# A change to a kernel

A Trainium2 kernel in Tile. Each change is traced through the code before it is run; then its result is given, and at the end why.

## The inputs

From the reference program:

~~~python
D_MODEL = 2048
BATCH = 1
SEQ = 256
DEPTH = 1
GRID_W = 64
CTX_LEN = 256
EPS = 1e-6
M_HEADS = 8
M_HEAD_DIM = 128
M_WIDTH = M_HEADS * M_HEAD_DIM
M_CHUNK = 128
CONV_K = 5
F_BIAS_LO = 3.0
F_BIAS_HI = 6.0
A_HEADS = 8
A_HALF_DIM = 64
A_V_DIM = 2 * A_HALF_DIM
A_WIDTH = A_HEADS * A_V_DIM
Q_BLOCK = 128
ROPE_BASE = 10000.0
P_HEADS = 8
N_KEYS = 128
N_EXPERTS = N_KEYS * N_KEYS
P_KEY_DIM = 256
P_TOPK = 16
TOKEN_BLOCK = 128
IN_SIZES = (M_WIDTH, M_WIDTH, M_WIDTH, M_WIDTH, 4 * M_HEADS, A_WIDTH, A_WIDTH, A_WIDTH, D_MODEL, D_MODEL)
P_IN = sum(IN_SIZES)
GATE_OFFSET = 4 * M_WIDTH
kernel_name = 'hybrid_mlstm_diffattn_peer_dit_layer'
_drawn_inputs = setup_inputs
def setup_inputs(seed: int = 0) -> dict:
    key = jax.random.key(seed)
    ks = jax.random.split(key, 24)
    f32 = jnp.float32
    D = D_MODEL
    def nrm(k, shape, scale):
        return jax.random.normal(k, shape, f32) * scale
    f_bias = np.zeros((P_IN,), np.float32)
    f_lin = np.linspace(F_BIAS_LO, F_BIAS_HI, M_HEADS, dtype=np.float32)
    f_bias[GATE_OFFSET + M_HEADS:GATE_OFFSET + 2 * M_HEADS] = f_lin
    f_bias[GATE_OFFSET + 3 * M_HEADS:GATE_OFFSET + 4 * M_HEADS] = f_lin
    return {
        'x': nrm(ks[0], (BATCH, SEQ, D), 1.0),
        'c': nrm(ks[1], (BATCH, D), 1.0),
        'ctx': nrm(ks[2], (BATCH, CTX_LEN, D), 1.0),
        'c_ctx': nrm(ks[3], (D,), 1.0),
        'w_mod': nrm(ks[4], (DEPTH, D, 6 * D), 0.5 * D ** -0.5),
        'b_mod': nrm(ks[5], (DEPTH, 6 * D), 0.02),
        'norm1_w': 1.0 + nrm(ks[6], (DEPTH, D), 0.02),
        'w_in': nrm(ks[7], (DEPTH, D, P_IN), D ** -0.5),
        'b_in': nrm(ks[8], (DEPTH, P_IN), 0.02) + jnp.asarray(f_bias),
        'conv_w': nrm(ks[9], (DEPTH, CONV_K, 2 * M_WIDTH), CONV_K ** -0.5),
        'conv_b': nrm(ks[10], (DEPTH, 2 * M_WIDTH), 0.02),
        'm_norm_w': 1.0 + nrm(ks[11], (DEPTH, M_HEADS, M_HEAD_DIM), 0.02),
        'lambdas': nrm(ks[12], (DEPTH, 4, A_HALF_DIM), 0.1),
        'a_norm_w': 1.0 + nrm(ks[13], (DEPTH, A_V_DIM), 0.02),
        'w_pa': nrm(ks[14], (DEPTH, M_WIDTH, D), M_WIDTH ** -0.5),
        'w_pb': nrm(ks[15], (DEPTH, A_WIDTH, D), A_WIDTH ** -0.5),
        'w_out': nrm(ks[16], (DEPTH, D, D), D ** -0.5),
        'norm2_w': 1.0 + nrm(ks[17], (DEPTH, D), 0.02),
        'w_pq': nrm(ks[18], (DEPTH, D, P_HEADS * P_KEY_DIM), D ** -0.5),
        'sub_keys': nrm(ks[19], (DEPTH, P_HEADS, 2, N_KEYS, P_KEY_DIM // 2), (P_KEY_DIM // 2) ** -0.5),
        'expert_u': nrm(ks[20], (DEPTH, N_EXPERTS, D), D ** -0.5),
        'expert_v': nrm(ks[21], (DEPTH, N_EXPERTS, D), (P_HEADS * P_TOPK) ** -0.5),
        'final_norm_w': 1.0 + nrm(ks[22], (D,), 0.02),
    }
def setup_inputs(seed=0):
    import zlib
    import numpy as np
    out = dict(_drawn_inputs(seed))
    spreads = {}
    factors = {'b_mod': 3.341,
     'norm1_w': 8.0,
     'conv_b': 30.315,
     'm_norm_w': 8.0,
     'lambdas': 7.283,
     'a_norm_w': 8.0,
     'norm2_w': 8.0,
     'w_pq': 3.797,
     'sub_keys': 3.756,
     'expert_u': 4.238,
     'expert_v': 3.782,
     'final_norm_w': 7.997}
    for name, (base, spread) in spreads.items():
        noise = np.random.default_rng([zlib.crc32(name.encode()), seed]).standard_normal(out[name].shape)
        drawn = base * np.exp(spread * noise) if base else spread * noise
        out[name] = jnp.asarray(drawn.astype(out[name].dtype))
    for name, factor in factors.items():
        out[name] = (out[name] * factor).astype(out[name].dtype)
    return out
~~~

## The kernel

This version passes the check below. Parts that the changes do not touch are left out, as marked.

~~~python
import math
from contextlib import ExitStack
import numpy as np
import concourse.bass as bass
import concourse.tile as tile
from concourse import mybir
import concourse._compat as _compat
def _quiet(msg, *args, **kwargs):
    pass
_compat.warn_once_per_call_stack = _quiet
_compat.log.warn_once_per_call_stack = _quiet
F32 = mybir.dt.float32
# ... lines 13 to 15 left out
U32 = mybir.dt.uint32
AF = mybir.ActivationFunctionType
OP = mybir.AluOpType
AX = mybir.AxisListType
PSUM = bass.MemoryType.PSUM
DRAM = bass.MemoryType.DRAM
P = 128
D = 2048
T = 256
KT = D // P
HEADS = 8
EPS = 1e-6
LAM_INIT = 0.8 - 0.6 * math.exp(-0.3 * 0)
M_SCALE = 128 ** -0.5
A_SCALE = 64 ** -0.5
NEG = -3.4028235e38
OFF = {"qm": 0, "km": 1024, "vm": 2048, "zm": 3072, "gm": 4096, "qa": 4128, "ka": 5152,
       "va": 6176, "ga": 7200, "gb": 9248}
COLS = {"qm": 1024, "km": 1024, "vm": 1024, "zm": 1024, "qa": 1024, "ka": 1024, "va": 1024,
# ... lines 35 to 40 stand in the diff
N_BLOCKS = sum(CAPS)
NOWHERE = N_BLOCKS * P
N_EXPERTS = P * P
LIST_ORDER = [(0, 0), (0, 1)] + [b for i in range(31) for b in ((0, i + 2), (1, i), (2, i))] + [
    (0, 33), (1, 31), (0, 34), (2, 31), (1, 32), (2, 32)]
def build(tc, a, dump=None):
    nc = tc.nc
    mm = nc.tensor.matmul
    dump = dump or {}
    def show(name, t, *i):
        if name in dump:
            nc.sync.dma_start(dump[name][i] if i else dump[name], t)
    cst = tc.alloc_tile_pool(name="cst", bufs=1)
    dr = tc.alloc_tile_pool(name="dr", bufs=1, space=DRAM)
    def col(shape, name, src=None, dt=F32):
        t = cst.tile(shape, dt, name=name)
        if src is not None:
            nc.gpsimd.dma_start(t, src)
        return t
    def load(src, pool, bufs, queue=nc.sync):
        r = pool.tile([P, 1024], F32, name="raw", tag="raw", bufs=bufs)
        queue.dma_start(r, src)
        return r
    rings = []
    def stage(src, ring=None):
        if ring is None:
            ring = rings.pop(0)
            rings.append(ring)
        pool, bufs = ring
        r = load(src, pool, bufs[0])
        h = pool.tile([P, 1024], F32R, name="hi", tag="hi", bufs=bufs[1])
        nc.scalar.copy(h, r)
        l = pool.tile([P, 1024], F32R, name="lo", tag="lo", bufs=bufs[2])
# ... lines 74 to 81 stand in the diff
                yield a["w_pb" if kp < 4 else "w_pa"][blk, kp % 4]
        for n in ("w_out", "w_pq"):
            for i in range(32):
                yield a[n][i // 8, i % 8]
        for i in range(2 * P):
            yield a["expert_u"][i // 2, i % 2]
        for i in range(N_LIST, P):
            for hf_ in range(2):
                yield a["expert_v"][i * P:(i + 1) * P, hf_ * 1024:(hf_ + 1) * 1024]
    ahead = []
    todo = pieces()
    look = [1]
    def take():
        while len(ahead) < look[0]:
            src = next(todo, None)
            ahead.append(None if src is None else stage(src))
        return ahead.pop(0)
    def row_to_all(dst, src, n):
        nc.gpsimd.dma_start(dst, bass.AP(tensor=src.tensor, offset=src.offset, ap=[[0, P], [1, n]]))
    def b3(t, n):
        return t.unsqueeze(2).to_broadcast([P, t.shape[1], n])
    ctc = col([P, 2, KT], "ctc")
    nc.sync.dma_start(ctc, a["c_cols"])
    ident = col([P, P], "ident")
# ... lines 106 to 112 stand in the diff
    nc.vector.memset(mhalf, -0.5)
    sf = col([P, KT, 2], "sf")
    mod2 = col([P, 2, KT], "mod2")
    iota = col([P, P], "iota")
    bic = col([P, 64], "bic")
# ... lines 118 to 123 stand in the diff
    def rstd(pool, ss, n, w, name):
        v = pool.tile([P, w], F32, name=name + "v", bufs=1)
        nc.vector.tensor_scalar(v, ss, 1.0 / n, EPS, op0=OP.mult, op1=OP.add)
        r = pool.tile([P, w], F32, name=name, bufs=1)
        nc.gpsimd.tensor_tensor(r, v, mhalf[:, :w], op=OP.pow)
        return r
    psA = tc.alloc_tile_pool(name="psA", bufs=4, space=PSUM)
    psM = tc.alloc_tile_pool(name="psM", bufs=4, space=PSUM)
    def acc_tile():
        return psA.tile([P, 512], F32, name="acc", tag="acc")
    def m_tile():
        return psM.tile([P, 512], F32, name="m", tag="m")
    gco = tc.alloc_tile_pool(name="gco", bufs=1, side="right")
    acol = gco.tile([P, 2, 40], F32, name="acol")
    ecol = gco.tile([P, 2, 40], F32, name="ecol")
    wcol = gco.tile([P, 2, 40], F32, name="wcol")
    mcol = gco.tile([P, 40], F32, name="mcol")
    mrow = gco.tile([40, T], F32, name="mrow")
    def brow_tile(row, blk):
        b = gco.tile([P, 512], F32, name="brow", tag="brow", bufs=2)
        row_to_all(b, a["b_in_rows"][row, blk * 512:(blk + 1) * 512], 512)
        return b
# ... lines 146 to 158 left out
    def step(q):
        while q:
# ... lines 161 to 165 left out
    def pump(rate, ahead=2, beside=0):
        for i, (q, r) in enumerate(((front, ahead), (back, rate), (side, beside))):
            credit[i] += r if q else 0
            while credit[i] > 0.99:
                credit[i] -= 1
                step(q)
    def weave(*gs):
        gs = list(gs)
        while gs:
# ... lines 175 to 180 left out
    def drain():
        while front or back:
            step(front)
            step(back)
    def token_part(acc, hl, kp, lhs, first, last):
        for ti in range(len(acc)):
            for k2 in range(2):
                for i, (sa, sb) in enumerate(PASS):
                    mm(acc[ti], lhsT=lhs(sa, ti, 2 * kp + k2), rhs=hl[sb][:, k2 * 512:(k2 + 1) * 512],
                       start=first and k2 == 0 and i == 0, stop=last and k2 == 1 and i == 2)
    def chan_part(acc, hl, kp, rhs, n, first, last):
        for c in range(4):
            for k2 in range(2):
                k = 2 * kp + k2
                for i, (sa, sb) in enumerate(PASS):
                    for g in range(n):
                        w = (c if n == 1 else g) % 2
                        mm(acc[c][:, g * T:(g + 1) * T],
                           lhsT=hl[sb][:, k2 * 512 + c * P:k2 * 512 + (c + 1) * P], rhs=rhs(sa, g, k),
                           start=first and k2 == 0 and i == 0 and w == 0,
                           stop=last and k2 == 1 and i == 2 and w == 1, skip_group_check=True)
    def h_lhs(s, t, k):
# ... lines 203 to 205 left out
        if g is not None:
            next(g)
            front.append(g)
    def token_block(lhs, n, done, *rate):
        acc = [acc_tile() for _ in range(n)]
        for kp in range(8):
            token_part(acc, take(), kp, lhs, kp == 0, kp == 7)
            pump(*rate)
        finish(done, acc)
    def half(acc, c):
        return acc[c // 2][:, (c % 2) * T:(c % 2 + 1) * T]
    def chan_block(nk, rhs, n, done, *rate):
        acc = [acc_tile() for _ in range(2 * n)]
        view = acc if n == 2 else [half(acc, c) for c in range(4)]
        for kp in range(nk):
            chan_part(view, take(), kp, rhs, n, kp == 0, kp == nk - 1)
            pump(*rate)
        finish(done, acc)
    stg = tc.alloc_tile_pool(name="stg", bufs=1)
# ... lines 225 to 236 stand in the diff
    gwp = st.tile([P, KT, 104], F32, name="gwp")
    nc.gpsimd.dma_start(gwp, a["w_gate"])
    gbias = cst.tile([104, 1], F32, name="gbias")
    nc.gpsimd.dma_start(gbias, a["gate_bias"])
    nc.gpsimd.dma_start(iota, a["iota"])
    nc.gpsimd.dma_start(bic, a["b_in_cols"])
    def tokens():
        for i in range(4):
            nc.sync.dma_start(xt[i], (a["x"] if i < 2 else a["ctx"])[(i % 2) * P:(i % 2 + 1) * P, :])
            yield
        for i in range(4):
            ss = st.tile([P, 1], F32, name=f"ss{i}")
            nc.scalar.activation(sq, xt[i], AF.Square, accum_out=ss)
            yield
            rs = rstd(st, ss, D, 1, f"rs{i}")
            nc.vector.tensor_scalar(xt[i], xt[i], rs, None, op0=OP.mult)
            yield
            for j in range(4):
                tp = m_tile()
                for k in range(4):
                    nc.tensor.transpose(tp[:, k * P:(k + 1) * P], xt[i][:, (4 * j + k) * P:(4 * j + k + 1) * P], ident)
                d = xt[i][:, j * 512:(j + 1) * 512]
# ... lines 259 to 270 stand in the diff
            mm(pc[:, 2 * s:2 * s + 2], lhsT=r4[:, s * P:(s + 1) * P], rhs=sel4, start=True, stop=True)
        m = mod1[k]
        for s in range(2):
            nc.vector.tensor_scalar(m[:, s, :], pc[:, 2 * s:2 * s + 2], b1c[:, s, k:k + 1], float(s),
                                    op0=OP.add, op1=OP.add)
        nc.vector.tensor_scalar(m[:, 1, :], m[:, 1, :], nwc[:, 0, k:k + 1], None, op0=OP.mult)
        yield
    def gate_part(k, hf):
        mm(g_ps[0:104, :], lhsT=gwp[:, k, :], rhs=hf, start=k == 0, stop=k == 15)
    hfs = []
    def h_chunk(k):
        mc = mod1[k]
        hf = st.tile([P, 512], F32, name="hf", tag="hf", bufs=2)
        for c in range(2):
            w = slice(c * T, (c + 1) * T)
            nc.scalar.activation(hf[:, w].rearrange("p (i t) -> p i t", i=2), x4[:, 2 * c:2 * c + 2, k * P:(k + 1) * P],
                                 AF.Identity, bias=mc[:, 0, c:c + 1], scale=mc[:, 1, c:c + 1])
        for c in range(2):
            w = slice(c * T, (c + 1) * T)
            nc.vector.tensor_copy(hT(0, c, k), hf[:, w])
            nc.gpsimd.tensor_tensor(hT(1, c, k), hf[:, w], hT(0, c, k).bitcast(F32), op=OP.subtract)
        hfs.append(hf)
        yield
        if k:
            gate_part(k - 1, hfs[k - 1])
        if k == KT - 1:
# ... lines 297 to 308 stand in the diff
            nc.gpsimd.dma_start(s_dram.rearrange("o (k p) -> (o k) p", p=P), crow)
# ... lines 310 to 331 stand in the diff
    stx.release()
    SLOT = HEADS * (P + 1)
    t4 = tc.alloc_tile_pool(name="t4", bufs=10, reuse_waits="tile")
    def slot(name):
        return t4.tile([P, SLOT], F32, name=name, tag="t4")
    def s8(t, n=P):
        return t[:, 0:HEADS * n].rearrange("p (h d) -> p h d", h=HEADS)
    vxc = [slot(f"vxc{i}") for i in range(2)]
    kcx = [slot(f"kcx{i}")[:, 0:1024] for i in range(2)]
    va = [slot(f"va{i}")[:, 0:1024] for i in range(4)]
    vxl = [slot(f"vxl{i}") for i in range(2)]
    vx = [s8(t, P + 1) for t in vxl + vxc]
    mid = tc.alloc_tile_pool(name="mid", bufs=1, reuse_waits="tile")
    cn = mid.tile([P, HEADS, 2, P + 1], F32, name="cn")
    kL = mid.tile([P, HEADS, T], F32, name="kL")
    rope = [mid.tile([P, T], F32, name=n) for n in ("cosT", "sinT")]
    cw = mid.tile([P, 5, 16], F32, name="cw")
    cb = mid.tile([P, 16], F32, name="cb")
    for t, n in ((cw, "conv_w_cols"), (cb, "conv_b_cols"), (rope[0], "cosT"), (rope[1], "sinT")):
        nc.gpsimd.dma_start(t, a[n])
    for t in vx:
        nc.gpsimd.memset(t[:, :, P:P + 1], 1.0)
    def vm_done(blk, b):
        def f(acc):
            for i in range(4):
                nc.vector.tensor_tensor(vx[i][:, 4 * blk:4 * blk + 4, 0:P],
                                        acc[i].rearrange("p (h d) -> p h d", h=4),
                                        b.rearrange("p (h d) -> p h d", h=4), op=OP.add)
        return f
    def va_done(blk):
        b = brow_tile(0, blk)
        def f(acc):
            for i in range(4):
# ... lines 365 to 370 stand in the diff
            part = mp.tile([P, 2, KT], F32, name="part", tag="part", bufs=1)
            bias = mp.tile([P, KT], F32, name="mbias", tag="mbias", bufs=1)
            nc.gpsimd.dma_start(bias, a["bmod_rest"][q])
            for h in range(2):
                cr = mp.tile([P, 1024], F32, name="cr", tag="cr", bufs=1)
                nc.gpsimd.dma_start(cr, s_dram[0:1, h * 1024:(h + 1) * 1024].to_broadcast([P, 1024]))
                for i in range(KT):
                    r = load(a["w_mod2"][q, h, i], mp, bufs, nc.gpsimd)
                    nc.vector.scalar_tensor_tensor(r, r, 1.0, cr, op0=OP.mult, op1=OP.mult,
                                                   accum_out=part[:, h, i:i + 1])
                    yield
            d = mod2[:, q] if q < 2 else bias
            nc.vector.tensor_tensor(part[:, 0], part[:, 0], part[:, 1], op=OP.add)
            nc.vector.tensor_tensor(d, part[:, 0], bias, op=OP.add)
            if q == 1:
                nc.vector.scalar_tensor_tensor(d, d, 1.0, nwc[:, 1], op0=OP.add, op1=OP.mult)
            if q > 1:
                pr = m_tile()
                nc.tensor.transpose(pr[0:KT, 0:P], d, ident)
                row = mp.tile([KT, P], F32, name="grow", tag="grow", bufs=1)
                nc.vector.tensor_copy(row, pr[0:KT, 0:P])
# ... lines 392 to 398 left out
    def gate_rows():
        gi, gf, lf, t1, cum = [t.rearrange("p n t -> p (n t)")[0:40, 0:512] for t in
                               [mp.tile([P, 2, T + 4], F32, name="xp", tag="xp", bufs=4) for _ in range(3)]
                               + [mp.tile([P, 2, T], F32, name="y", tag="y", bufs=2) for _ in range(2)]]
# ... lines 403 to 414 left out
        nc.vector.scalar_tensor_tensor(lf, gf, 0.0, t1, op0=OP.min, op1=OP.subtract)
        nc.vector.memset(cum, 0.0)
        nc.vector.memset(t1, 0.0)
        for c in range(2):
            for d in range(2):
                nc.vector.tensor_tensor_scan(seg(cum, c, d), seg(lf, c, d), seg(t1, c, d), 0.0, op0=OP.add, op1=OP.add)
# ... lines 421 to 424 left out
        nc.vector.tensor_tensor(lf, gi, cum, op=OP.subtract)
        nc.vector.tensor_scalar(t1[:, T:], lf[:, T:], sm[:, 0:1], None, op0=OP.add)
# ... lines 427 to 437 left out
        nc.vector.tensor_tensor(t1[:, 0:T], cum[:, 0:T], mrow, op=OP.add)
# ... lines 439 to 442 left out
        tp = m_tile()
# ... lines 444 to 449 left out
        tp = m_tile()
        mm(tp[:, 0:40], lhsT=ones[0:40, :], rhs=dg, start=True, stop=True)
# ... lines 452 to 454 left out
    pump(1)
# ... lines 456 to 464 left out
    def conv(pool, xp, ch, n, y=None):
        if y is None:
            y = pool.tile([P, n, T], F32, name="y", tag="y", bufs=2)
        nc.vector.tensor_scalar(y, xp[:, :, 0:T], cw[:, 0, ch:ch + 1], cb[:, ch:ch + 1], op0=OP.mult, op1=OP.add)
        for j in range(1, 5):
            nc.vector.scalar_tensor_tensor(y, xp[:, :, j:j + T], cw[:, j, ch:ch + 1], y, op0=OP.mult, op1=OP.add)
        return y
    def km_done(blk):
        def f(acc):
            xps = [conv_in(mp, acc[c], 2, bias_of("km", 4 * blk + c), 4) for c in range(4)]
            yield
            for c in range(4):
# ... lines 477 to 479 left out
                nc.scalar.activation(kL[:, h, :], y[:, 0], AF.Silu)
                nc.scalar.activation(y[:, 1], y[:, 1], AF.Silu)
                yield
                tp = m_tile()
                for s in range(2):
                    nc.tensor.transpose(tp[:, s * P:(s + 1) * P], y[:, 1, s * P:(s + 1) * P], ident)
                for s in range(2):
                    nc.scalar.copy(kcx[s][:, h * P:(h + 1) * P], tp[:, s * P:(s + 1) * P])
# ... lines 488 to 495 left out
    def rope_apply(dst, raw, rot):
# ... lines 497 to 500 left out
        nc.vector.tensor_tensor(dst, raw, rot, op=OP.add)
    def ka_done(blk):
        def f(acc):
# ... lines 504 to 509 left out
            for _ in range(2):
# ... lines 511 to 515 left out
    def ctx_state():
        for h in range(HEADS):
# ... lines 518 to 525 left out
            ps = m_tile()
            for d in range(2):
                for s in range(2):
                    mm(ps[:, d * 129:(d + 1) * 129], lhsT=kcx[s][:, h * P:(h + 1) * P], rhs=wvs[2 * d + s],
                       start=s == 0, stop=s == 1)
            nc.scalar.copy(cn[:, h].rearrange("p a b -> p (a b)"), ps[:, 0:258])
# ... lines 532 to 534 left out
    token_block(h_lhs, 4, vm_done(1, brow_tile(1, 1)), 3)
    for blk in range(2):
        chan_block(8, h_rhs, 2, km_done(blk), (2.2, 1.9)[blk], 1.7)
    token_block(h_lhs, 4, va_done(0), 1.9, 1.7)
    front.append(ctx_state())
    token_block(h_lhs, 4, va_done(1), 2.4, 2)
    drain()
    mp.release()
    kp_ = tc.alloc_tile_pool(name="kp", bufs=1, reuse_waits="tile")
    kA = kp_.tile([P, HEADS, 512], F32, name="kA")
    mp = tc.alloc_tile_pool(name="mq", bufs=1, reuse_waits="tile")
    back.append(mod_rest(mp, (1,), 3))
    for blk in range(2):
# ... lines 548 to 550 left out
    hcp.release()
    at = tc.alloc_tile_pool(name="at", bufs=1, side="right", reuse_waits="tile")
    qp = tc.alloc_tile_pool(name="qp", bufs=1, reuse_waits="tile")
    qA = qp.tile([P, HEADS, T], F32, name="qA")
    qL = qp.tile([P, HEADS, T], F32, name="qL")
    sso = at.tile([P, 16], F32, name="sso")
    def qa_done(blk):
        def f(acc):
            raw = at.tile([P, 4, T], F32, name="qraw", tag="qraw", bufs=1)
            for c in range(4):
                nc.scalar.activation(raw[:, c], half(acc, c), AF.Identity, bias=bias_of("qa", 4 * blk + c))
            rot = swapped(at, raw)
            for _ in range(2):
                yield
            for c in range(0, 4, 2):
                rope_apply(qA[:, 4 * blk + c:4 * blk + c + 2, :], raw[:, c:c + 2], rot[:, c:c + 2])
                yield
        return f
    for blk in range(2):
# ... lines 570 to 575 stand in the diff
    row_to_all(anw, a["a_norm_w"], P)
    nc.vector.tensor_scalar(anw, anw, 1.0 - LAM_INIT, None, op0=OP.mult)
    le = at.tile([P, 4], F32, name="le")
    for i in range(2):
        lp = at.tile([P, 64], F32, name="lp", tag="lp", bufs=1)
        nc.vector.tensor_tensor(lp, lamt[:, i * P:i * P + 64], lamt[:, i * P + 64:(i + 1) * P], op=OP.mult)
        nc.vector.reduce_sum(le[:, i:i + 1], lp, axis=AX.X)
    nc.scalar.activation(le[:, 0:2], le[:, 0:2], AF.Exp)
    nc.vector.tensor_tensor(le[:, 2:3], le[:, 1:2], le[:, 0:1], op=OP.subtract)
    nc.vector.tensor_scalar(le[:, 3:4], le[:, 2:3], -LAM_INIT, None, op0=OP.add)
    nlam = le[:, 3:4]
    def attention():
        its = [(h, qt) for h in range(HEADS) for qt in range(2)]
        live = {}
        parts = {}
        def split(h):
            k2 = at.tile([P, 2, 512], F32R, name="k2", tag=("qraw", "rot")[h % 2], bufs=1)
            q2 = at.tile([P, 2, T], F32R, name="q2", tag="q2", bufs=2)
            klo = at.tile([P, 512], F32R, name="klo", tag="klo", bufs=2)
            qlo = at.tile([P, T], F32R, name="qlo", tag="qlo", bufs=2)
            k, q = kA[:, h, :], qA[:, h, :]
            for m in range(2):
# ... lines 598 to 601 left out
                nc.gpsimd.tensor_tensor(klo[r], k[r], k2[r, m].bitcast(F32), op=OP.subtract)
                nc.gpsimd.tensor_tensor(qlo[r], q[r], q2[r, m].bitcast(F32), op=OP.subtract)
                nc.gpsimd.dma_start(q2[o, m], qlo[r])
            parts[h] = k2, klo, q2
        def scores(i):
# ... lines 607 to 610 left out
            for m in range(2):
                r = slice(m * 64, (m + 1) * 64)
                w = slice(qt * P, (qt + 1) * P)
                ps = m_tile()
                mm(ps, lhsT=q2[:, m, w], rhs=k2[:, m], start=True, stop=False)
                mm(ps, lhsT=q2[r, m, w], rhs=klo[r], start=False, stop=True)
                nc.vector.reduce_max(z[:, m:m + 1], ps, axis=AX.X)
                nc.vector.tensor_scalar(z[:, 2 + m:3 + m], z[:, m:m + 1], -A_SCALE, None, op0=OP.mult)
                p = at.tile([P, 512], F32, name="pr", tag="pr", bufs=4)
                nc.scalar.activation(p, ps, AF.Exp, bias=z[:, 2 + m:3 + m], scale=A_SCALE,
# ... lines 621 to 623 left out
        def mix(i):
# ... lines 625 to 627 left out
            nc.vector.scalar_tensor_tensor(pr[0], pr[0], z[:, 6:7], pr[1], op0=OP.mult, op1=OP.add)
            tp = m_tile()
# ... lines 630 to 632 left out
            nc.scalar.copy(aT, tp)
            live[i] = aT
        def values(i):
            h, qt = its[i]
            aT = live.pop(i)
            ps = m_tile()
            for j in range(4):
                mm(ps[:, 0:P], lhsT=aT[:, j * P:(j + 1) * P], rhs=va[j][:, h * P:(h + 1) * P],
                   start=j == 0, stop=j == 3)
            o = o_all[qt][:, h * P:(h + 1) * P]
            nc.vector.tensor_copy(o, ps[:, 0:P])
# ... lines 644 to 666 left out
    def mlstm():
        hm = [slot(f"hm{i}")[:, 0:1024] for i in range(2)]
        hm_of.extend(hm)
        show("kL", kL)
        show("qL", qL)
        live = {}
        def decay(h):
# ... lines 674 to 677 left out
            qk = m_tile()
            for s in range(2):
                mm(qk[:, s * T:(s + 1) * T], lhsT=kL[:, h, s * P:(s + 1) * P], rhs=qL[:, h, :], start=True, stop=True)
            qs = ml.tile([P, 2, T], F32, name="qs", tag="qs", bufs=2)
            dd = ml.tile([P, 2, 2, T], F32, name="dd", tag="dd", bufs=2)
            for d in range(2):
                g = d * 32 + h
                nc.scalar.activation(qs[:, d], mb[:, d * T:(d + 1) * T], AF.Exp, bias=mcol[:, g:g + 1], scale=-1.0)
                for s in range(2):
                    b = dd[:, d, s, s * P:(s + 1) * P]
                    nc.vector.tensor_scalar(b, mb[:, d * T + s * P:d * T + (s + 1) * P], acol[:, s, g:g + 1], 0.0,
                                            op0=OP.subtract, op1=OP.max)
# ... lines 690 to 706 left out
        def out(h, t):
            qs, dd, _ = live[h]
            nm = m_tile()
            for d in range(2):
                r = nm[:, d * 129:(d + 1) * 129]
                rows = [s for s in range(2) if (s <= t if d == 0 else s >= t)]
                mm(r, lhsT=qs[:, d, t * P:(t + 1) * P], rhs=cn[:, h, d, :], start=True, stop=False)
                for s in rows:
                    mm(r, lhsT=dd[:, d, s, t * P:(t + 1) * P], rhs=vx[s][:, h, :], start=False, stop=s == rows[-1])
# ... lines 716 to 722 left out
            nc.vector.scalar_tensor_tensor(o, nm[:, 129:129 + P], nd[:, 1:2], o, op0=OP.mult, op1=OP.add)
# ... lines 724 to 741 left out
        for t in range(2):
            nc.vector.tensor_tensor(s8(hm[t]), s8(hm[t]), b3(rsm[:, t * 8:(t + 1) * 8], P), op=OP.mult)
            zg = ml.tile([P, 1024], F32, name="zg", tag="dd", bufs=2)
            nc.scalar.activation(zg, zs[t], AF.Sigmoid)
# ... lines 746 to 753 left out
            yield
            for c in range(4):
                h = 4 * blk + c
                conv(at, xps[c], h, 1, qL[:, h:h + 1, :])
                yield
        return f
    def zm_done(blk):
        b = brow_tile(2, blk)
        def f(acc):
            for i in range(2):
                w = slice(blk * 512, (blk + 1) * 512)
                nc.vector.tensor_tensor(zs[i][:, w], acc[i], b, op=OP.add)
        return f
    def gate_done(dst, nm, blk, func):
        def f(acc):
            for c in range(4):
                i = 4 * blk + c
                nc.scalar.activation(dst[blk][:, c, :], half(acc, c), func, bias=bias_of(nm, i))
        return f
# ... lines 773 to 780 stand in the diff
    ssm = ml.tile([P, 16], F32, name="ssm")
    mr = tc.alloc_tile_pool(name="mr", bufs=1, reuse_waits="tile")
    side.append(mod_rest(mr, (3,), bufs=3))
    nc.scalar.activation(qL, qL, AF.Silu)
    back.append(mlstm())
    pump(1)
    ga4 = kA.rearrange("p a b -> p (a b)").rearrange("p (b c t) -> p b c t", b=4, c=4)
    ga = [ga4[:, b] for b in range(4)]
    for blk in range(4):
        chan_block(8, h_rhs, 1, gate_done(ga, "ga", blk, AF.Identity), 1, 2, 0.3)
    drain()
    ml.release()
    gb = [t[:, 4 * i:4 * i + 4, :] for t in (qA, qL) for i in range(2)]
    yx = tc.alloc_tile_pool(name="yx", bufs=1, reuse_waits="tile")
    def y_tile(i):
        if i < 6:
            return t4.tile([P, SLOT], F32R, name=f"yT{i}", tag="t4")[:, 0:1024].rearrange("p (k t) -> p k t", k=4)
        return yx.tile([P, 4, T], F32R, name=f"yT{i}")
    yT = [[[y_tile(4 * i + 2 * s + j) for j in range(2)] for s in range(2)] for i in range(2)]
    def branches():
        for i, src in enumerate((o_all, hm_of)):
            for c in range(0, 8, 2):
                tp = m_tile()
# ... lines 804 to 809 left out
                nc.scalar.copy(hi, tv)
                nc.vector.tensor_tensor(lo, tv, hi.bitcast(F32), op=OP.subtract)
# ... lines 812 to 818 left out
    for blk in range(4):
# ... lines 820 to 823 left out
    mgT = [mg.tile([P, KT, T], F32R, name=f"mgT{s}") for s in range(2)]
    for blk in range(4):
# ... lines 826 to 829 left out
        def pa_done(acc):
            for c in range(4):
# ... lines 832 to 834 left out
                nc.vector.tensor_tensor(g, g, gb[blk][:, c, :], op=OP.add)
                nc.scalar.copy(mgT[0][:, i, :], g)
                nc.vector.tensor_tensor(mgT[1][:, i, :], g, mgT[0][:, i, :].bitcast(F32), op=OP.subtract)
        chan_block(4, lambda s, g, k: yT[0][s][k // 4][:, k % 4, :], 1, pb_done, 0, 2, 0.6)
        chan_block(4, lambda s, g, k: yT[1][s][k // 4][:, k % 4, :], 1, pa_done, 0, 2, 0.6)
    while side:
# ... lines 841 to 844 left out
    h2 = [[h2p.tile([P, T], F32R, name=f"h2{s}_{k}") for k in range(KT)] for s in range(2)]
# ... lines 846 to 852 left out
    x1T = rp.tile([P, KT, T], F32, name="x1T")
    ss2 = rp.tile([P, 2, 5], F32, name="ss2")
    def out_done(blk):
        def f(acc):
            w = slice(blk * 512, (blk + 1) * 512)
            for t in range(2):
# ... lines 859 to 861 left out
                nc.vector.tensor_tensor(x, x, y, op=OP.add)
# ... lines 863 to 866 left out
                tp = m_tile()
                for c in range(4):
                    nc.tensor.transpose(tp[:, c * P:(c + 1) * P], xs[t][:, (4 * blk + c) * P:(4 * blk + c + 1) * P], ident)
                nc.scalar.copy(x1T[:, 4 * blk:4 * blk + 4, t * P:(t + 1) * P], tp.rearrange("p (c t) -> p c t", c=4))
        return f
    for blk in range(4):
        token_block(lambda s, t, k: mgT[s][:, k, t * P:(t + 1) * P], 2,
                    out_done(blk), 0)
    drain()
    rs_all = m_tile()
    nc.vector.reduce_sum(ss2[:, :, 4], ss2[:, :, 0:4], axis=AX.X)
    rs2 = rstd(rp, ss2[:, :, 4], D, 2, "rs2")
    for t in range(2):
        dg = rp.tile([P, P], F32, name=f"dg{t}")
        nc.vector.tensor_scalar(dg, ident, rs2[:, t:t + 1], None, op0=OP.mult)
        mm(rs_all[:, t * P:(t + 1) * P], lhsT=ones, rhs=dg, start=True, stop=True)
    for t in range(2):
        nc.sync.dma_start(x1_dram[t * P:(t + 1) * P, 1536:], xs[t][:, 1536:])
    for k in range(KT):
# ... lines 886 to 888 left out
        nc.vector.scalar_tensor_tensor(h2[1][k], x, mod2[:, 0, k:k + 1], h2[0][k].bitcast(F32),
                                       op0=OP.add, op1=OP.subtract)
# ... lines 891 to 906 left out
    for blk in range(4):
        def q_done(acc):
            for c in range(0, 4, 2):
                i = 4 * blk + c
                nc.scalar.copy(qT[:, i:i + 2, :], acc[c // 2].rearrange("p (a b) -> p a b", a=2))
# ... lines 912 to 915 left out
    psG = tc.alloc_tile_pool(name="psG", bufs=2, space=PSUM)
    psS = tc.alloc_tile_pool(name="psS", bufs=6, space=PSUM)
# ... lines 918 to 924 left out
    def retrieve(t):
        def scores(t, i):
            ps = psG.tile([P, 4, P], F32, name="g", tag="g")
            for ii in range(4):
                mm(ps[:, ii, :], lhsT=qT[:, i + ii, t * P:(t + 1) * P], rhs=skT[:, i + ii, :], start=True, stop=True)
            sc = tk.tile([P, 4, P], F32, name="sc", tag="sc", bufs=2)
            nc.scalar.copy(sc, ps)
# ... lines 932 to 949 left out
        for h in range(HEADS):
            cs = tk.tile([P, 16, 16], F32, name="cs", tag="cs", bufs=2)
            nc.gpsimd.tensor_tensor(cs, b3(tv4[:, h, 0, :], 16),
                                    tv4[:, h, 1, :].unsqueeze(1).to_broadcast([P, 16, 16]), op=OP.add)
# ... lines 954 to 957 left out
        nc.vector.tensor_tensor(e, gv, gv[:, :, 0:1].to_broadcast([P, HEADS, 16]), op=OP.subtract)
# ... lines 959 to 980 left out
        ps = psG.tile([P, 4, P], F32, name="g", tag="g")
        for i, src in enumerate((ii[0], ii[1], e)):
            nc.tensor.transpose(ps[:, i, :], src.rearrange("p h i -> p (h i)"), ident)
            nc.vector.tensor_copy(slots[i][:, t * P:(t + 1) * P], ps[:, i, :])
        yield
    def u_pair(i1, rate):
        ps = psS.tile([P, 2, T], F32, name="s", tag="s")
        for e in range(2):
            for hf_ in range(2):
                hl = take()
                for kk in range(8):
                    k = hf_ * 8 + kk
                    for i, (sa, sb) in enumerate(PASS):
                        mm(ps[:, e, :], lhsT=hl[sb][:, kk * P:(kk + 1) * P], rhs=h2[sa][k],
                           start=k == 0 and i == 0, stop=k == 15 and i == 2)
                pump(rate)
        return ps
# ... lines 998 to 1001 left out
    def gate_map(t):
        for q in range(0, P, 4):
            ps = psG.tile([P, 4, P], F32, name="g", tag="g")
            for i in range(4):
# ... lines 1006 to 1010 left out
                mm(ps[:, i, :], lhsT=o1, rhs=o2, start=True, stop=True)
            nc.scalar.copy(gates[:, :, q:q + 4], ps.rearrange("p t i -> p i t"))
# ... lines 1013 to 1020 left out
    def lists():
        ls = tc.alloc_tile_pool(name="ls", bufs=1, side="right", reuse_waits="tile")
# ... lines 1023 to 1030 left out
        nc.vector.tensor_scalar(t0[:, 0:1], number[:, 0:1], 1.0, None, op0=OP.add)
        nc.vector.tensor_scalar(number, iota[:, 0:N_LIST], float(P), t0[:, 0:1], op0=OP.mult, op1=OP.add)
# ... lines 1033 to 1037 left out
        for c in range(2):
            nc.vector.tensor_tensor(kind[:, 1 + c], uses[:, c], kind[:, 0], op=OP.subtract)
        flat = kind.rearrange("p c i -> p (c i)")
        pre, tot = (psG.tile([P, 4, P], F32, name="g", tag="g").rearrange("p a b -> p (a b)")[:, 0:3 * N_LIST]
                    for _ in range(2))
        mm(pre, lhsT=tri, rhs=flat, start=True, stop=True)
        mm(tot, lhsT=ones, rhs=flat, start=True, stop=True)
# ... lines 1045 to 1049 left out
        for c in range(3):
            nc.vector.tensor_tensor_scan(rank[:, c], tot[:, c * N_LIST:(c + 1) * N_LIST], put[:, c], 0.0,
                                         op0=OP.add, op1=OP.add)
        nc.vector.tensor_tensor(rf, rf, tot, op=OP.subtract)
        nc.vector.tensor_tensor(rf, rf, pre, op=OP.add)
# ... lines 1055 to 1057 left out
        for c in range(3):
            nc.vector.scalar_tensor_tensor(put[:, c], rank[:, c], float(CAPS[c] * P), kind[:, c],
                                           op0=OP.is_lt, op1=OP.mult)
            nc.vector.scalar_tensor_tensor(rank[:, c], rank[:, c], float(BASE[c] * P - NOWHERE), put[:, c],
                                           op0=OP.add, op1=OP.mult)
        nc.vector.tensor_tensor(pf, flat, pf, op=OP.subtract)
        for d, x in ((over, put), (place, rank)):
            nc.vector.tensor_tensor(d, x[:, 0], x[:, 1], op=OP.add)
            nc.vector.tensor_tensor(d, d, x[:, 2], op=OP.add)
        nc.gpsimd.dma_start(over_dram, over)
        yield
        nc.vector.tensor_scalar(place, place, float(NOWHERE), None, op0=OP.add)
        placei = ls.tile([P, 2, N_LIST], I32, name="placei")
        hl = ls.tile([P, 2, N_LIST], F32, name="hl")
# ... lines 1072 to 1074 left out
        nc.vector.tensor_copy(hl, placei)
        yield
        ps = psG.tile([P, 4, P], F32, name="g", tag="g")
        for i in range(N_LIST):
            o1 = gm.tile([P, P], F32, name="o1", tag="o1", bufs=4)
            nc.gpsimd.tensor_scalar(o1, iota, hl[:, 1, i:i + 1], None, op0=OP.is_equal)
            o2 = gm.tile([P, P], F32, name="o2", tag="o2", bufs=4)
            nc.vector.tensor_scalar(o2[:, 0:N_BLOCKS], iota[:, 0:N_BLOCKS], hl[:, 0, i:i + 1], number[:, i:i + 1],
                                    op0=OP.is_equal, op1=OP.mult)
            mm(ps[:, 0, 0:N_BLOCKS], lhsT=o1, rhs=o2[:, 0:N_BLOCKS], start=i == 0, stop=i == N_LIST - 1)
            if i % 4 == 3:
                yield
        mm(ps[:, 1, 0:N_LIST], lhsT=ones, rhs=over, start=True, stop=True)
        nc.vector.reduce_sum(t0[:, 0:1], ps[:, 1, 0:N_LIST], axis=AX.X)
# ... lines 1089 to 1091 left out
        nc.vector.tensor_scalar(e, ps[:, 0, 0:N_BLOCKS], -1.0, None, op0=OP.add)
        nc.vector.tensor_scalar(hole, e, 0.0, float(N_EXPERTS + 1), op0=OP.is_lt, op1=OP.mult)
        nc.vector.tensor_tensor(hole, hole, e, op=OP.add)
# ... lines 1095 to 1099 left out
    def plan():
        yield from retrieve(0)
        for _ in weave(gate_map(0), retrieve(1)):
# ... lines 1103 to 1112 left out
    pump(1)
    for i1 in range(0, P, 2):
        ps = u_pair(i1, 0.9)
        if i1 >= N_LIST:
            nc.scalar.activation(act_tail[:, i1 - N_LIST:i1 - N_LIST + 2, :], ps, AF.Gelu)
            continue
        act = gm.tile([P, 2, T], F32, name="act", tag="act", bufs=2)
        nc.scalar.activation(act, ps, AF.Gelu)
# ... lines 1121 to 1139 left out
    def split(raw):
        h = stg.tile([P, 1024], F32R, name="hi", tag="hi", bufs=3)
        nc.scalar.copy(h, raw)
        l = stg.tile([P, 1024], F32R, name="lo", tag="lo", bufs=3)
        nc.vector.tensor_tensor(l, raw, h.bitcast(F32), op=OP.subtract)
# ... lines 1145 to 1155 left out
    def halves(src, n, name, bufs):
        r = [av.tile([P, n], F32R, name=f"{name}{s}", tag=f"{name}{s}", bufs=bufs) for s in range(2)]
        nc.scalar.copy(r[0], src)
        nc.vector.tensor_tensor(r[1], src, r[0].bitcast(F32), op=OP.subtract)
        return r
    def v_part(hl, ins, t, hf_, first=False, last=False, cs=(0, 1)):
        for i, (sa, sb) in enumerate(PASS):
            for c in cs:
                mm(out_acc[t][hf_ * 2 + c], lhsT=ins[sa], rhs=hl[sb][:, c * 512:(c + 1) * 512],
                   start=first and i == 0, stop=last and i == 2, skip_group_check=True)
    look[0] = 3
    for e in range(P - N_LIST):
        ins = halves(act_tail[:, e, :], T, "d", 2)
        for hf_ in range(2):
            hl = take()
            for t in range(2):
                v_part(hl, [x[:, t * P:(t + 1) * P] for x in ins], t, hf_, first=e == 0)
# ... lines 1173 to 1204 left out
    for n in range(N_LAST):
        raw, ins = next_list(n + 2)
        for hf_ in range(2):
            hl = split(raw[:, hf_ * 1024:(hf_ + 1) * 1024])
            for t in ins:
                v_part(hl, ins[t], t, hf_)
    fn = tc.alloc_tile_pool(name="fn", bufs=1, reuse_waits="tile")
    s4 = fn.tile([P, 2, 5], F32, name="s4")
    def residual(t, c):
# ... lines 1214 to 1217 left out
        nc.vector.tensor_tensor(x, x, y, op=OP.add)
# ... lines 1219 to 1235 left out
    (k0, _), (k1, _), (k2, _) = LIST_ORDER[N_LAST:]
# ... lines 1237 to 1242 left out
    for hf_ in range(2):
        hls = [split(r[:, hf_ * 1024:(hf_ + 1) * 1024]) for r in (r0, r2)]
        for c in range(2):
            for hl, ins, last in zip(hls, (i0, i2), (False, True)):
                v_part(hl, ins[1], 1, hf_, last=last, cs=(c,))
# ... lines 1248 to 1251 left out
    for p in (fn, av, fin, psV, vst, *held, tkr, stg, cst, dr):
        p.release()
def lay_out(inputs):
    g = {k: np.asarray(v) for k, v in inputs.items()}
    f = np.float32
# ... lines 1257 to 1259 left out
    r["c_cols"] = np.stack([g["c"][0], g["c_ctx"]]).reshape(2, KT, P).transpose(2, 0, 1)
    wm = g["w_mod"][0]
    r["w_mod1"] = wm[:, :4096].reshape(4, 4, P, 2, KT, P).transpose(4, 0, 2, 1, 3, 5).reshape(KT, 4, P, 1024)
    wm2 = wm[:, 4096:].reshape(2, 1024, 4, KT, P).transpose(2, 0, 3, 4, 1)
# ... lines 1264 to 1266 left out
    r["bmod_rest"] = bm[[3, 4, 2, 5]].reshape(4, KT, P).transpose(0, 2, 1)
    r["c_row"] = g["c"].reshape(KT, P)
    r["bmod_cols"] = bm[:2].reshape(2, KT, P).transpose(2, 0, 1)
    r["norm_cols"] = np.stack([g["norm1_w"][0], g["norm2_w"][0]]).reshape(2, KT, P).transpose(2, 0, 1)
    w = g["w_in"][0]
    r["w_in"] = np.stack([w[:, OFF[n] + b * 512:OFF[n] + (b + 1) * 512].reshape(8, 2, P, 512).transpose(0, 2, 1, 3)
                          .reshape(8, P, 1024) for n, b in BLOCKS])
    b = g["b_in"][0]
    r["w_gate"] = np.zeros((P, KT, 104), f)
    r["gate_bias"] = np.zeros((104, 1), f)
    for i, at in ((0, 0), (2, 32), (1, 64), (3, 96)):
        c = 4096 + 8 * i
        r["w_gate"][:, :, at:at + 8] = w[:, c:c + 8].reshape(KT, P, 8).transpose(1, 0, 2)
        r["gate_bias"][at:at + 8, 0] = b[c:c + 8]
    r["b_in_rows"] = np.stack([b[OFF[n]:OFF[n] + 1024] for n in ("va", "vm", "zm")])
    r["b_in_cols"] = np.concatenate([b[OFF[n]:OFF[n] + COLS[n]].reshape(-1, P) for n in
                                     ("qm", "km", "qa", "ka", "ga", "gb")]).T
    r["conv_w_cols"] = g["conv_w"][0].reshape(5, 16, P).transpose(2, 0, 1)
    r["conv_b_cols"] = g["conv_b"][0].reshape(16, P).T
    r["m_norm_w"] = g["m_norm_w"][0].reshape(1024)
    r["lambdas"] = g["lambdas"][0].reshape(256)
    r["a_norm_w"] = g["a_norm_w"][0]
    for n in ("w_pa", "w_pb", "w_out", "w_pq"):
        m = g[n][0]
        k = m.shape[0] // 256
        r[n] = m.reshape(k, 2, P, 4, 512).transpose(3, 0, 2, 1, 4).reshape(4, k, P, 1024)
    r["sub_keys"] = g["sub_keys"][0].reshape(16, P, P).transpose(2, 0, 1)
    r["expert_u"] = g["expert_u"][0].reshape(P, P, 2, 8, P).transpose(0, 2, 4, 3, 1).reshape(P, 2, P, 1024)
    r["expert_v"] = g["expert_v"][0]
# ... lines 1296 to 1302 stand in the diff
    r["cosT"] = np.tile(np.cos(ang).astype(f).T, (4, 1))
    sin = np.sin(ang).astype(f).T
    r["sinT"] = np.concatenate([-sin, sin, -sin, sin])
    return {k: np.ascontiguousarray(v) for k, v in r.items()}
def kernel(**inputs):
    import concourse.bacc as bacc
    from concourse.bass_utils import run_bass_kernel_spmd
    arrays = lay_out(inputs)
    nc = bacc.Bacc("TRN2", target_bir_lowering=False, num_devices=1)
    a = {k: nc.dram_tensor(k, v.shape, mybir.dt.from_np(v.dtype), kind="ExternalInput").ap() for k, v in arrays.items()}
    a["out"] = nc.dram_tensor("out", (T, D), F32, kind="ExternalOutput").ap()
    with tile.TileContext(nc, schedule_with_timeline_sim=True) as tc:
        build(tc, a)
    r = run_bass_kernel_spmd(nc, [arrays], core_ids=[0])
    return r.results[0]["out"].reshape(1, T, D)
~~~

## The check

Each version is built for the chip and then run in the instruction-level simulator with its race detector on. The run must end, and the outputs must be finite and agree with the reference within bounds. A version can fail by a data race, a semaphore race, a deadlock, NaN or inf, wrong values, a read of memory that it has not written, or a refusal by the build. The simulator fills memory that was never written with NaN and refuses most reads of bytes that still belong to an earlier tile. Tile gives a tile its slot at its first write; tiles of one tag take their slots in the order in which the code first writes them, while other ready work may be reordered; a deadlock over slots is found when the kernel is built.

## Change 1, to the kernel above

~~~diff
--- before.py
+++ after.py
@@ -35,6 +35,7 @@
         "ga": 2048, "gb": 2048}
 BLOCKS = [(n, b) for n in ("vm", "km", "va", "ka", "qa", "qm", "zm", "ga", "gb")
           for b in range(COLS[n] // 512)]
+FIRST = (("vm", 0), ("zm", 0))
 N_LIST = P - 4
 CAPS = (35, 33, 33)
 BASE = (0, 35, 68)
@@ -74,8 +75,12 @@
         nc.vector.tensor_tensor(l, r, h.bitcast(F32), op=OP.subtract)
         return h, l
     def pieces():
+        first = [BLOCKS.index(b) for b in FIRST]
+        for kp in range(8):
+            for i in first:
+                yield a["w_in"][i, kp]
         for i in range(len(BLOCKS)):
-            for kp in range(8):
+            for kp in range(8 if i not in first else 0):
                 yield a["w_in"][i, kp]
         for blk in range(4):
             for kp in range(8):
@@ -106,7 +111,7 @@
     nc.sync.dma_start(ident, a["ident"])
     b1c = col([P, 2, KT], "b1c", a["bmod_cols"])
     nwc = col([P, 2, KT], "nwc", a["norm_cols"])
-    sel4 = col([4, 2], "sel4", a["sel4"])
+    sel4 = col([P, 2], "sel4", a["sel4"])
     ones = col([P, P], "ones")
     nc.vector.memset(ones, 1.0)
     mhalf = col([P, 16], "mhalf")
@@ -118,6 +123,7 @@
     g_dram = dr.tile([2, KT, P], F32, name="g_dram")
     s_dram = dr.tile([1, D], F32, name="s_dram")
     m_dram = dr.tile([40, T], F32, name="m_dram")
+    z_dram = dr.tile([T, 512], F32, name="z_dram")
     x1_dram = dr.tile([T, D], F32, name="x1_dram")
     ag_dram = [dr.tile([N_EXPERTS + P, 2 * P], F32, name=f"ag{t}_dram") for t in range(2)]
     over_dram = dr.tile([P, N_LIST], F32, name="over_dram")
@@ -225,12 +231,12 @@
     STG = stg, (3, 3, 3)
     rings.append(STG)
     stx = tc.alloc_tile_pool(name="stx", bufs=1)
+    MOD_BUFS = 11
     st = tc.alloc_tile_pool(name="st", bufs=1)
     nc.scalar.activation(sf, ctc.rearrange("p s k -> p k s"), AF.Silu)
-    s1 = st.tile([P, KT, P], F32R, name="s1")
-    nc.vector.memset(s1.bitcast(F32), 0.0)
-    nc.scalar.copy(s1[:, :, 0:2], sf)
-    nc.vector.tensor_tensor(s1[:, :, 2:4], sf, s1[:, :, 0:2].bitcast(F32), op=OP.subtract)
+    s1 = st.tile([P, KT, 32], F32, name="s1")
+    nc.vector.memset(s1, 0.0)
+    nc.vector.tensor_copy(s1[:, :, 0:2], sf)
     x4 = st.tile([P, 4, D], F32, name="x4")
     xt = [x4[:, i, :] for i in range(4)]
     sq = st.tile([P, D], mybir.dt.bfloat16, name="sq")
@@ -259,12 +265,13 @@
                 (nc.vector.tensor_copy if j % 2 else nc.scalar.copy)(d, tp)
                 yield
     vm_brow = brow_tile(1, 0)
+    zm_brow = brow_tile(2, 0)
     vm_acc = [acc_tile() for _ in range(4)]
     g_ps = m_tile()
     mod1 = {}
     def mod_evac(k, ps):
-        r4 = st.tile([4, T], F32, name="r4", tag="r4", bufs=2)
-        nc.vector.tensor_copy(r4, ps[0:4, 0:T])
+        r4 = st.tile([P, T], F32, name="r4", tag="r4", bufs=2)
+        nc.vector.tensor_copy(r4, ps[:, 0:T])
         yield
         pc = m_tile()
         for s in range(2):
@@ -297,12 +304,20 @@
             yield
             gate_part(k, hf)
         yield
-    VM_AT = [(2 * j + 2, 2) for j in range(6)]
+    zm_acc = []
+    def first_part(j):
+        (vm_part, zm_part)[j % 2](j // 2)
     def vm_part(kp):
         token_part(vm_acc, take(), kp, h_lhs, kp == 0, kp == 7)
+    def zm_part(kp):
+        if kp == 0:
+            zm_acc.extend(m_tile() for _ in range(2))
+        token_part(zm_acc, take(), kp, h_lhs, kp == 0, kp == 7)
     back.append(tokens())
+    part = 0
+    ready = [0]
     for k in range(KT):
-        if k == 3:
+        if k == 4:
             crow = st.tile([KT, P], F32, name="crow")
             nc.gpsimd.dma_start(crow, a["c_row"])
             nc.scalar.activation(crow, crow, AF.Silu)
@@ -310,22 +325,27 @@
         mod1[k] = st.tile([P, 2, 2], F32, name="mc", tag="mc", bufs=4)
         ps = m_tile()
         for kp in range(4):
-            hl = stage(a["w_mod1"][k, kp], (stx, (4, 3, 3)) if kp % 2 else STG)
+            w = load(a["w_mod1"][k, kp], stx, MOD_BUFS)
             for k4 in range(4):
-                for b in range(2):
-                    mm(ps[:, 0:T], lhsT=s1[:, 4 * kp + k4, :], rhs=hl[b][:, k4 * T:(k4 + 1) * T],
-                       start=kp == 0 and k4 == 0 and b == 0, stop=kp == 3 and k4 == 3 and b == 1)
-            pump(4 if k < 2 else 1)
-            if (k, kp) in VM_AT:
-                vm_part(VM_AT.index((k, kp)))
+                mm(ps[32 * k4:32 * k4 + 32, 0:T], lhsT=s1[:, 4 * kp + k4, :], rhs=w[:, k4 * T:(k4 + 1) * T],
+                   start=kp == 0, stop=kp == 3, skip_group_check=True)
+            pump(2 if k < 6 else 1)
+            if kp % 2:
+                if part // 2 * 2 + 1 < ready[0]:
+                    first_part(part)
+                    part += 1
+                ready[0] = len(hfs)
         g = mod_evac(k, ps)
         next(g)
         front.append(g)
         back.append(h_chunk(k))
-    look[0] = 2
-    for kp, n in ((6, 3), (7, 2)):
-        vm_part(kp)
-        pump(n)
+        look[0] = 2
+    while part < 16:
+        while part // 2 * 2 + 1 >= len(hfs):
+            pump(1)
+        first_part(part)
+        part += 1
+        pump(2)
     look[0] = 3
     drain()
     st.release()
@@ -365,6 +385,10 @@
                 nc.vector.tensor_tensor(va[i][:, blk * 512:(blk + 1) * 512], acc[i], b, op=OP.add)
         return f
     vm_done(0, vm_brow)(vm_acc)
+    early = kL.rearrange("p h t -> p (h t)")[:, 0:1024].rearrange("p (i d) -> p i d", i=2)
+    for i in range(2):
+        nc.vector.tensor_tensor(early[:, i], zm_acc[i], zm_brow, op=OP.add)
+        nc.gpsimd.dma_start(z_dram[i * P:(i + 1) * P, :], early[:, i])
     mp = tc.alloc_tile_pool(name="mp", bufs=1, reuse_waits="tile")
     def mod_rest(mp, qs, bufs=4):
         for q in qs:
@@ -570,6 +594,8 @@
         chan_block(8, h_rhs, 1, qa_done(blk), 2)
     o_all = [slot(f"o{i}")[:, 0:1024] for i in range(2)]
     zs = [slot(f"zs{i}")[:, 0:1024] for i in range(2)]
+    for i in range(2):
+        nc.gpsimd.dma_start(zs[i][:, 0:512], z_dram[i * P:(i + 1) * P, :])
     lamt = at.tile([P, 256], F32, name="lamt")
     row_to_all(lamt, a["lambdas"], 256)
     anw = at.tile([P, P], F32, name="anw")
@@ -773,8 +799,7 @@
     back.append(attention())
     for blk in range(2):
         chan_block(8, h_rhs, 1, qm_done(blk), 2)
-    for blk in range(2):
-        token_block(h_lhs, 2, zm_done(blk), 2)
+    token_block(h_lhs, 2, zm_done(1), 2)
     drain()
     at.release()
     ml = tc.alloc_tile_pool(name="ml", bufs=1, side="right", reuse_waits="tile")
@@ -1296,7 +1321,7 @@
     r["final_norm_w"] = g["final_norm_w"]
     r["ident"] = np.eye(P, dtype=f)
     r["iota"] = np.tile(np.arange(P, dtype=f), (P, 1))
-    r["sel4"] = np.array([[1, 0], [0, 1], [1, 0], [0, 1]], f)
+    r["sel4"] = np.tile(np.eye(32, 2, dtype=f), (4, 1))
     inv = (f(10000.0) ** (-np.arange(0, 32, 2, dtype=f) / f(32))).astype(f)
     t = np.arange(T)
     ang = np.concatenate([(t // 64).astype(f)[:, None] * inv, (t % 64).astype(f)[:, None] * inv], axis=1)
~~~

### Trace

1. The hunks in order:
 - `FIRST` names `("vm",0)` and `("zm",0)`.
 - `pieces()` interleaves those two blocks and skips them later.
 - `sel4` goes from [4,2] to [128,2]; the last hunk changes its data to match.
 - A DRAM tile `z_dram` [256,512] is added.
 - `stx` now holds 11 `raw` tiles.
 - `s1` becomes [128,16,32] F32.
 - `zm_brow` is a second `brow` tile.
 - `r4` becomes [128,256].
 - `zm_acc` is two psM tiles; `first_part` alternates vm and zm; `crow` moves to k == 4.
 - The mod1 loop uses plain fp32 matmuls in four 32-row output slices and gates the parts through `ready`.
 - `early` is a view of `kL`, sent to `z_dram`; `zs` columns 0:512 are loaded from it.
 - The zm token block 0 is removed.

2. Weight order. `take()` follows `pieces()`, which now yields vm0/kp0, zm0/kp0, vm0/kp1, and so on to zm0/kp7. `first_part(j)` calls `(vm_part, zm_part)[j % 2](j // 2)`: j=0 is vm kp0, j=1 is zm kp0, j=9 is zm kp4, j=15 is zm kp7. After 16 pieces comes index 1, ("vm",1), then km, va, ka, qa, qm. Zm0 yields `range(0)`, zm1 follows, then ga. The consumer calls vm 1, km, va, ..., qm, then only `zm_done(1)`. The orders match.

3. Mod matmul. For kp, k4 the lhsT is `s1[:, 4*kp+k4, :]`, [128,32], and rhs is `w[:, k4*T:(k4+1)*T]`, [128,256], both F32. The output starts at partition 0, 32, 64 or 96, which are legal column tiles. Does `start` on one slice erase another? By the Trainium skill's PSUM page the cleared region is the bank times the quadrants written, so each k4 clears only its own quadrant at kp=0, and kp=1..3 accumulate there. Column tiles share a row tile here (K=128), so the collision rule about different row tiles is not met.

4. Contents of `ps`. `s1` is zeroed by `memset` and then columns 0:2 receive `sf`; both run on VectorE, and the overlap is tracked. Rows 32·k4+0 and +1 hold the partial sums for c and c_ctx, and the other 30 rows are zero, written by the matmul. `r4` reads all 128 rows, all written. `sel4` is `np.tile(np.eye(32, 2), (4,1))`: row 32j selects column 0, row 32j+1 column 1. So `pc[:, 2s:2s+2]` is the sum over four k4 for both conditions, as before. Dropping the F32R split loses nothing, since the operands are now full fp32.

5. Space. Before, `stx` held 4+3+3 = 10 tiles of 4 KiB; now 11, so +4096 bytes. `s1` falls from 16·128·4 = 8192 to 16·32·4 = 2048, so −6144. `r4` keeps 1024 bytes per partition, and `sel4` keeps its 8. The net is smaller.

6. Part gating. Part j reads h chunks 2(j//2) and 2(j//2)+1. The test `part // 2 * 2 + 1 < ready[0]` for part 0 needs at least 2 emitted chunks; for part 15, 16. `hfs.append(hf)` follows both hT writes in program order, so every read has an earlier writer. The tail loop pumps until `len(hfs)` reaches 16, and part 15 needs 15 < 16, so it ends.

7. Is `mod1[k]` written before `h_chunk(k)` reads it? `pump` visits `front` first with ahead=2, and the remainder of `mod_evac(k)` is one step. The write therefore precedes. `tokens()` takes about 28 steps; at 8 per k it finishes in k=3, then chunks catch up at two steps each. Four `mc` buffers may delay a write of `mod1[4]`, but `h_chunk(0)` does not depend on that write.

8. psM slots. There are four: `g_ps` and two `zm_acc` are long-lived, leaving one. Does the remaining slot cycle? The order of first writes is ps(6), pc(5), ps(7), pc(6). With ps(6) in the only slot, pc(5) waits for its release. That needs ps(6)'s 16 matmuls and its copy into r4(6). The matmuls need only `s1` and w tiles, and none needs pc(5). Of two `r4` slots, r4(5) is held for pc(5), and r4(4) was freed by pc(4), so r4(6) has room. Then ps(6) frees, pc(5) runs, then ps(7).

9. At the moment zm starts: g_ps, ps and a pc may be live, so zm0 takes the fourth slot and zm1 waits for the pc, whose readers are two `tensor_scalar` ops already in the code. The vm and zm parts placed between ps(k+1)'s matmuls may depend on pc(k), but ps(k+1)'s later matmuls are independent ready work and can be scheduled ahead. This would be a cycle only if TensorE kept strict source order; under the stated rule it does not. Slot waits slow this phase without closing a cycle.

10. `brow` has two slots. `vm_brow` and `zm_brow` fill them. The third, `brow_tile(1, 1)`, comes after `vm_done(0, vm_brow)(vm_acc)` and after the `early` adds in the code, so both can be released.

11. `early`. `kL` flattens to 2048 columns; 0:1024 splits into 2×512. Each add has one [128,512] PSUM input and one SBUF input on VectorE, legal. The DMA to `z_dram` reads SBUF. Later `kL[:, h, :]` writes from `km_done(0)` overlap this view of the same tile, so they wait for the DMA by tracked dependency. `zm_acc` is freed by these adds.

12. `z_dram` is a pool tile; both row ranges are written, then read into `zs[i][:, 0:512]` with matching rows. The write precedes the read in code, and the completion wait comes from tracking. `zm_done(1)` writes 512:1024. The Sigmoid reads 1024 columns, all written.

13. t4 slots. `zs` is now first written before `o_all`. Ten slots hold vxc, kcx, va and vxl; after the drained `ctx_state`, vxc and kcx have no later printed user, giving four free for zs and o. `hm` still waits for later frees as before. The changed order takes the same count.

14. Names. `part` and `w` in `build` do not disturb nested functions, which bind their own. The lines around `crow` only move from k=3 to k=4; `s_dram` is still written before `mod_rest` reads it.

15. Weighing: no certain fault was found. The riskiest new access is the single rotating psM slot under `zm_acc`, closed by `r4` having `bufs=2` and by ps(k+1) not needing pc(k). The forecast is a pass, with residual risk of a slot deadlock at build.

Verdict before the run: it passes the check (chance of passing: 83 in 100).

### Result

The version passed the check. It also gave the right result on a Trainium2 chip.

## Why change 1 passed

A near version read memory that it had not written, or went out of bounds:

~~~text
RuntimeError: Attempt to read data for sbuf tensor hL03_109 (id: 25) accessed memory that's uninitialized
~~~

From that version to this one:

~~~diff
--- before.py
+++ after.py
@@ -342,4 +342,6 @@
         look[0] = 2
     while part < 16:
+        while part // 2 * 2 + 1 >= len(hfs):
+            pump(1)
         first_part(part)
         part += 1
~~~

It holds because every `token_part` is emitted after the `h_chunk` steps that write its operands. `first_part(14)` and `first_part(15)` use `kp` 7, so `token_part` reads chunks `2 * kp + k2`, 14 and 15. Chunk 15 is queued by `back.append(h_chunk(k))` only after the last trip's pumps, so it cannot be written before the tail loop. There `while part // 2 * 2 + 1 >= len(hfs): pump(1)` asks for `len(hfs)` of 16, and `hfs.append(hf)` stands after both `hT` writes. In the main loop `part // 2 * 2 + 1 < ready[0]` does the same with an earlier count.

The near version lacks just the two tail lines. Part 14 is then emitted with chunk 15 unwritten. Tile orders accesses from the order in which the code issues them, so a read issued before its writer gets no wait on it. The message reports an uninitialized read of `hL03_109`; that this tile holds chunk 15 is likely but not shown, because its naming lines are left out. The deciding rule comes from the code's emission order, and the message confirms it. The added lines remove that failure, and this version also gave the right result on the chip.

The trace in hindsight. Step 6 decided the case: part 15 needs index 15 below a count of 16, and `hfs.append(hf)` follows both writes. Step 15 ranked the psM slot as riskiest, while the near run failed at the order that step 6 had closed. The recounts agree: 28 token steps, 2048 `kL` columns, ten `t4` slots, and `s1` down 6144 against `stx` up 4096 bytes. Steps 6 and 7 rest partly on the left-out bodies of `h_lhs` and `step`; step 9 guesses which tiles are live. The pass settles the build doubts about psM, `brow` and `t4` slots; the chip result supports the column-tile matmuls and the `z_dram` round trip.

To carry over. When matmul parts are issued early from a generator-driven schedule, check for the last part, including the tail loop, that the code has already issued the writers of every chunk it reads; a tracked dependency needs the write to come first in the code.
